# A change to a kernel

A Trainium2 kernel in Tile. Each change is traced through the code before it is run; then its result is given, and at the end why.

## The inputs

From the reference program:

~~~python
D_MODEL = 1024
BATCH = 1
SEQ = 1024
DEPTH = 1
D_MIX = D_MODEL
D_POOL = D_MIX // 2
POOL_WINDOWS = (2, 4, 8, 16)
N_POOL_GROUPS = len(POOL_WINDOWS)
POOL_GROUP = D_POOL // N_POOL_GROUPS
HEAD_DIM = 64
D_ATTN = D_MIX - D_POOL
N_HEADS = D_ATTN // HEAD_DIM
N_KV_HEADS = 2
GQA_GROUP = N_HEADS // N_KV_HEADS
D_KV = N_KV_HEADS * HEAD_DIM
WINDOW = 128
BLOCK = 128
IN_WIDTHS = (D_POOL, D_POOL, D_ATTN, D_KV, D_KV, D_ATTN)
D_IN = sum(IN_WIDTHS)
EPS = 1e-6
NEG_INF = -1e30
CHUNK = 64
Q_BLOCK = 128
H_FOX = 8
H_CHK = 8
W_FOX = H_FOX * HEAD_DIM
W_CHK = H_CHK * HEAD_DIM
LEFT_CHUNKS = 8
MAX_REL = 128
N_REL = 2 * MAX_REL + 1
N_BRANCH = 2
D_FF = 4 * D_MODEL
NEG = -1e30
N_IN = 3 * W_FOX + H_FOX + 3 * W_CHK + N_BRANCH * D_MODEL
SPLITS = tuple(np.cumsum([W_FOX, W_FOX, W_FOX, H_FOX, W_CHK, W_CHK, W_CHK]).tolist())
_drawn_inputs = setup_inputs
def setup_inputs(seed=0):
    out = dict(first_inputs(seed))
    for name, value in second_inputs(seed + 1).items():
        if name != "x":
            out[name + "_2"] = value
    return out
def setup_inputs(seed=0):
    import zlib
    import numpy as np
    out = dict(_drawn_inputs(seed))
    spreads = {}
    factors = {'attn_sinks': 5.432,
     'norm1_2': 8.0,
     'rel_bias_2': 3.264,
     'norm2_2': 3.597,
     'final_norm_2': 2.673}
    for name, (base, spread) in spreads.items():
        noise = np.random.default_rng([zlib.crc32(name.encode()), seed]).standard_normal(out[name].shape)
        drawn = base * np.exp(spread * noise) if base else spread * noise
        out[name] = __import__('jax').numpy.asarray(drawn.astype(out[name].dtype))
    for name, factor in factors.items():
        out[name] = (out[name] * factor).astype(out[name].dtype)
    return out
~~~

## The kernel

This version passes the check below. Parts that the changes do not touch are left out, as marked.

~~~python
import heapq
import math
from collections import deque
from contextlib import ExitStack
import concourse.bass as bass
import concourse.tile as tile
from concourse import mybir
from concourse.masks import make_identity
from concourse._compat import with_exitstack
F32 = mybir.dt.float32
F32R = mybir.dt.float32r
I32 = mybir.dt.int32
AF = mybir.ActivationFunctionType
ALU = mybir.AluOpType
PSUM = bass.MemoryType.PSUM
S = 1024
D = 1024
KT = 8
NEG = -1e30
EPS = 1e-6
NU = 95
class Emit:
    def __init__(self, ctx, tc, a):
        self.tc, self.nc, self.a = tc, tc.nc, a
        pool = lambda n, b, **kw: ctx.enter_context(tc.tile_pool(name=n, bufs=b, **kw))
        self.cp = pool("const", 1)
# ... lines 27 to 36 stand in the diff
        self.pending = {}
    def at(self, dt, fn, tag=None):
        self.seq += 1
        heapq.heappush(self.heap, (self.t + dt, self.seq, fn, tag))
        if tag is not None:
            self.pending[tag] = (self.t + dt, self.seq)
    def _pop(self):
        _, q, fn, tag = heapq.heappop(self.heap)
        if tag is not None and self.pending.get(tag, (0, 0))[1] == q:
            del self.pending[tag]
        fn()
    def need(self, tag):
        while tag in self.pending:
            self._pop()
    def flush(self):
        while self.heap:
            self._pop()
    def pe(self, ns):
        self.t += ns
        while self.heap and self.heap[0][0] <= self.t:
            self._pop()
    def u(self, dt=F32, name="u"):
        return self.up.tile([128, 512], dt, name=name, tag="u")
    def row(self, name="r"):
        return self.sp.tile([128, 1040], F32, name=name, tag="r")
    def stat(self, n=4, name="st"):
        return self.st.tile([128, 8], F32, name=name, tag="st")
    def mmt(self):
        return self.mmp.tile([128, 512], F32, name="mm", tag="mm")
    def mm(self, out, lhsT, rhs, start, stop):
# ... lines 67 to 72 left out
    def hi(self, out, in_):
        self.nc.scalar.copy(out, in_)
    def lo(self, out, in0, hi, eng=None):
        (eng or self.nc.vector).tensor_tensor(out=out, in0=in0, in1=hi.bitcast(F32), op=ALU.subtract)
    def rstd(self, ss, n=1):
        p = self.nc.gpsimd
        y = self.stat(name="ry")[:, 0:n]
        p.tensor_scalar(out=y, in0=ss, scalar1=1.0 / D, scalar2=EPS, op0=ALU.mult, op1=ALU.add)
        p.tensor_tensor(out=y, in0=y, in1=self.mhalf[:, 0:n], op=ALU.pow)
        return y
class Weights:
# ... lines 84 to 87 left out
    def add(self, name, halves):
        self.index[name] = len(self.specs)
        self.specs.append((name, halves))
    def _dma(self):
        i = self.n_dma
        self.n_dma += 1
        tiles = []
        for src, k in self.specs[i][1]:
            r = self.e.u(name="wr")
            self.e.nc.sync.dma_start(out=r.rearrange("p (k f) -> p k f", k=k), in_=src)
            tiles.append(r)
        self.raw[i] = tiles
    def want(self, i_split, i_dma):
        n = len(self.specs)
        while self.n_dma <= min(max(i_dma, i_split), n - 1):
            self._dma()
        while self.n_split <= min(i_split, n - 1):
# ... lines 105 to 107 left out
            for r in self.raw.pop(i):
# ... lines 109 to 111 left out
                out.append((h, l))
            self.parts[self.specs[i][0]] = out
    def get(self, name, ahead=None):
        i = self.index[name]
        a = self.ahead_split if ahead is None else ahead
        self.want(i + a, i + max(a, self.ahead_dma))
        return self.parts[name]
    def pop(self, name):
        return self.parts.pop(name)
class Filler:
    def __init__(self, items):
        self.items = deque(items)
        self.done = set()
        self.cur = None
    def step(self):
        while True:
            if self.cur is None:
                if not self.items:
                    return None
                key, fn = self.items.popleft()
                self.cur = (key, fn())
            try:
                return next(self.cur[1])
# ... lines 135 to 140 stand in the diff
            if d is None:
                return
            ns -= d
    def ensure(self, keys):
        for k in keys:
            while k not in self.done:
                if self.step() is None:
                    assert k in self.done, k
        self.pump(0)
def run(gen):
    for _ in gen:
        pass
class Group:
    def __init__(self, e, kind, h, G, needs=()):
        self.e, self.kind, self.h, self.G, self.needs = e, kind, h, G, needs
        self.qs = list(range(4 * G, 4 * G + 4))
        back = {"swa": 1, "fox": 7, "chk": 4}[kind]
        self.k0 = {i: max(0, i - back) for i in self.qs}
        cols = {}
        for i in self.qs:
            for kb in range(self.k0[i], i + 1):
                cols.setdefault(kb, []).append(i)
        if kind == "chk" and G == 1:
            self.kbs = [3, 4, 2, 5, 1, 6, 0, 7]
        else:
# ... lines 166 to 171 stand in the diff
def block_kernel(ctx: ExitStack, tc: tile.TileContext, a: dict):
    e = Emit(ctx, tc, a)
    nc = e.nc
    W = Weights(e)
    ctx.enter_context(tc.manual_schedule())
    V, ACT, POOL, SY = nc.vector, nc.scalar, nc.gpsimd, nc.sync
    x_d, out_d = a["x"][0], a["out"][0]
    w_in, w_in2 = a["w_in"][0], a["w_in_2"][0]
# ... lines 180 to 186 left out
    W.add("k", colunit(w_in, 1536))
    W.add("v", colunit(w_in, 1664))
    W.add("q0", colunit(w_in, 1024))
    for p in range(4):
        W.add(f"ag{p}", colunit(w_in, 1792 + 128 * p))
        if p < 3:
            W.add(f"q{p + 1}", colunit(w_in, 1024 + 128 * (p + 1)))
        W.add(f"u{p}", colunit(w_in, 128 * p))
        W.add(f"pg{p}", colunit(w_in, 512 + 128 * p))
    for ch in range(2):
        for j in range(4):
            W.add(f"wo{ch}{j}", [rowhalf(a["w_out"][0], kt, ch) for kt in (2 * j, 2 * j + 1)])
    W.add("va0", colunit(w_in2, 1024, 256))
    W.add("ka0", colunit(w_in2, 512))
    W.add("qa0", colunit(w_in2, 0))
    fill2 = []
    for p in range(8):
        nm, c = ("a", 0) if p < 4 else ("c", 1544)
        pn, cn = ("a", 0) if p + 1 < 4 else ("c", 1544)
        if p + 1 < 8:
            fill2 += [(f"k{pn}{(p + 1) % 4}", cn + 512 + 128 * ((p + 1) % 4), "k"),
                      (f"q{pn}{(p + 1) % 4}", cn + 128 * ((p + 1) % 4), "q")]
        if p == 1:
            fill2.append(("va1", 1024 + 256, "v"))
        if p == 3:
            fill2.insert(len(fill2) - 2, ("vc0", 1544 + 1024, "v"))
        if p == 5:
            fill2.append(("vc1", 1544 + 1024 + 256, "v"))
        for j in range(2):
            fill2.append((f"g{2 * p + j}", 3080 + 128 * (2 * p + j), "g"))
    for name, c, kind in fill2:
        W.add(name, colunit(w_in2, c, 256 if kind == "v" else 128))
    for j in range(8):
        wa, wb = a["w_branch_a_2"][0], a["w_branch_b_2"][0]
        W.add(f"ab{j}", [(w[:, j * 128:(j + 1) * 128].rearrange("(k p) f -> p k f", p=128), 4) for w in (wa, wb)])
    for ch in range(2):
        for j in range(4):
            W.add(f"wp{ch}{j}", [rowhalf(a["w_out_2"][0], kt, ch) for kt in (2 * j, 2 * j + 1)])
    for c in range(8):
        for f in range(4):
            W.add(f"up{c}{f}", colunit(w_up, c * 512 + f * 128))
        for f in range(4):
            W.add(f"dn{c}{f}", [rowhalf(w_down, 4 * c + f, ch) for ch in range(2)])
    cp = e.cp
    xrows = []
    def load_x(t, eng):
        r = e.row("x")
        eng.dma_start(out=r[:, 0:D], in_=x_d[t * 128:(t + 1) * 128, :])
        return r
    xr = {t: load_x(t, SY if t % 2 == 0 else ACT) for t in range(4)}
    W.want(-1, 1)
    gains = cp.tile([128, 3, 8], F32, name="gains")
    for i, n in enumerate(("norm_pre", "norm1_2", "norm2_2")):
# ... lines 240 to 249 left out
    POOL.memset(e.mhalf, -0.5)
    zr = cp.tile([128, 128], F32R, name="zr")
    POOL.memset(zr.bitcast(F32), 0.0)
    def load_consts():
        SY.dma_start(out=sinks, in_=a["attn_sinks"].to_broadcast([128, 8]))
        SY.dma_start(out=dist, in_=a["c_dist"])
        SY.dma_start(out=ratio, in_=a["c_ratio"])
        SY.dma_start(out=pscale, in_=a["pool_scale"][0].rearrange("(k p) -> p k", p=128))
        SY.dma_start(out=fb, in_=a["forget_bias_2"].rearrange("o h -> h o"))
        V.tensor_scalar(out=pscale, in0=pscale, scalar1=0.5, scalar2=None, op0=ALU.mult)
        V.tensor_scalar(out=nsinks, in0=sinks, scalar1=-1.0, scalar2=None, op0=ALU.mult)
    def sumsq(src, acc):
        j = e.ssp.tile([128, 1024], F32, name="junk", tag="S")
        n = src.shape[-1]
        ACT.activation(j[:, 0:n], src, AF.Square, accum_out=acc)
    hT = {}
    def transpose_half(half, xs, gi, key):
        for k in range(KT):
            ps = e.tp.tile([128, 512], F32, name="tp", tag="T")
            for j in range(4):
                e.tr(ps[:, j * 128:(j + 1) * 128], xs[4 * half + j][:, k * 128:(k + 1) * 128], ident)
# ... lines 271 to 274 left out
            def f(ps=ps, h=h, l=l, g=g):
                V.scalar_tensor_tensor(out=l, in0=ps, scalar=g, in1=h.bitcast(F32), op0=ALU.mult, op1=ALU.subtract)
            e.at(500, f, (key, half, k))
            yield 436.0
# ... lines 279 to 282 left out
    def g_T(name, half, key, evac, pop=False, ahead=None):
        parts = W.get(name, ahead)
        ps = e.mmt()
        for k in range(KT):
            wh, wl = parts[k // 4]
            c = slice((k % 4) * 128, (k % 4) * 128 + 128)
            e.need((key, half, k))
            h, l = hT[key, half, k]
            e.mm(ps, wh[:, c], h, k == 0, False)
            e.mm(ps, wh[:, c], l, False, False)
            e.mm(ps, wl[:, c], h, False, k == KT - 1)
            yield 650.0
# ... lines 295 to 297 left out
    def unit(name, key, evac):
        yield from g_T(name, 0, key, evac)
        yield from g_T(name, 1, key, evac, pop=True)
# ... lines 301 to 308 left out
    def split(src, key=None, dt=0.0, store=None, eng=None):
# ... lines 310 to 329 left out
    def k_evac2(kind, p):
        def evac(ps, half):
            kl = e.u(F32R, "kl")
            for j in range(2):
# ... lines 334 to 339 left out
                def f(kh=kh, r=r, j=j):
                    o = slice(64 * (1 - j), 64 * (1 - j) + 64)
                    ACT.copy(kh[o], ps[r])
                    V.tensor_tensor(out=kl[r], in0=ps[r], in1=kh[r].bitcast(F32), op=ALU.subtract)
                e.at(600 + 400 * j, f, ("k", kind, h, half))
        return evac
    def k_evac1(ps, half):
        for j in range(2):
# ... lines 348 to 351 left out
            ACT.copy(kh[0:64], ps[r])
            def f(kh=kh, kl=kl, r=r, j=j):
                ACT.copy(kh[64:128], ps[r])
                V.tensor_tensor(out=kl[0:64], in0=ps[r], in1=kh[0:64].bitcast(F32), op=ALU.subtract)
            e.at(600 + 400 * j, f, ("k", "swa", j, half))
    vT = {}
    def v_evac1(ps, half):
        t = e.u(name="vT")
        ACT.copy(t, ps)
        vT[half] = t
    def v_finish1(half):
        ps = e.tp.tile([128, 512], F32, name="tp", tag="T")
# ... lines 364 to 366 left out
        for j in range(2):
            v = e.u(F32R, "v")
            vv = v.rearrange("p (a d) -> p a d", d=128)
            src = ps[:, j * 256:(j + 1) * 256].rearrange("p (a d) -> p a d", d=64)
            ACT.copy(vv[:, :, 0:64], src)
            def f(vv=vv, src=src):
                V.tensor_tensor(out=vv[:, :, 64:128], in0=src, in1=vv[:, :, 0:64].bitcast(F32), op=ALU.subtract)
            e.at(500, f, ("v", "swa", half))
# ... lines 375 to 377 left out
        yield 436.0
    def g_V(kind, g, t, last):
        name = f"v{kind[0] if kind == 'chk' else 'a'}{g}"
        parts = W.get(name)
        half, c = t // 4, slice((t % 4) * 128, (t % 4) * 128 + 128)
        ps = e.mmt()
        for k in range(KT):
            wh, wl = parts[k // 2]
            cc = slice((k % 2) * 256, (k % 2) * 256 + 256)
            e.need(("h1", half, k))
            h, l = hT["h1", half, k]
            e.mm(ps[:, 0:256], h[:, c], wh[:, cc], k == 0, False)
            e.mm(ps[:, 0:256], h[:, c], wl[:, cc], False, False)
            e.mm(ps[:, 0:256], l[:, c], wh[:, cc], False, k == KT - 1)
            yield 327.0
# ... lines 393 to 396 left out
        src = ps[:, 0:256].rearrange("p (a d) -> p a d", d=64)
        ACT.copy(vv[:, :, 0:64], src)
        def f():
            V.tensor_tensor(out=vv[:, :, 64:128], in0=src, in1=vv[:, :, 0:64].bitcast(F32), op=ALU.subtract)
        e.at(600, f, ("v", kind, g, t))
        for j in range(4):
            Vt[kind, 4 * g + j, t] = v[:, j * 128:(j + 1) * 128]
    def unit_V(kind, g):
        for t in range(8):
            yield from g_V(kind, g, t, t == 7)
    cb, cT = {}, [None]
    def fox_D(g, i):
        h, w = g.h, (i + 1) * 128
        if (h not in cb):
            cb[h] = [e.u(name="cb") for _ in range(2)]
            for j in range(2):
                SY.dma_start(out=cb[h][j], in_=a["c_d"][h:h + 1, j * 512:(j + 1) * 512].to_broadcast([128, 512]))
        d = e.u(name="sb") if g.G == 0 else e.row("sb")
# ... lines 415 to 418 left out
        POOL.affine_select(out=d[:, w - 128:w], in_=d[:, w - 128:w], pattern=[[-1, 128]], compare_op=ALU.is_ge,
# ... lines 420 to 423 left out
    def att_A(g, j):
        kind, h, i = g.kind, g.h, g.qs[j]
# ... lines 426 to 431 left out
        ps = e.ssp.tile([128, 1024], F32, name="S", tag="S")
        e.need(("q", kind, h, i // 4))
# ... lines 434 to 436 left out
        for half in range(2):
# ... lines 438 to 440 left out
            e.need(("k", kind, hk, half))
            c = slice(lo - 512 * half, hi - 512 * half)
            e.mm(ps[:, lo:hi], q, KH[kind, hk, half][:, c], True, False)
            e.mm(ps[:, lo:hi], q[rows], KL[kind, hk, half][:, c], False, True)
# ... lines 445 to 451 left out
        else:
            d = e.row("sb") if w > 512 else e.u(name="sb")
# ... lines 454 to 459 left out
        def f1():
            V.tensor_tensor_reduce(out=d[:, 0:w], in0=ps[:, k0:k1], in1=b, op0=ALU.add, op1=ALU.min,
                                   scale=sc, scalar=3e38, accum_out=nm)
            if kind == "swa":
                V.tensor_tensor(out=nm, in0=nm, in1=nsinks[:, h:h + 1], op=ALU.min)
        def f2():
            ACT.activation(d[:, 0:w], d[:, 0:w], AF.Exp, bias=nm, scale=-1.0, accum_out=g.sm[:, j:j + 1])
            if kind == "swa":
                ACT.activation(g.rc[:, 4 + j:5 + j], nm, AF.Exp, bias=sinks[:, h:h + 1], scale=1.0)
        def f3():
            s = g.sm[:, j:j + 1]
            if kind == "swa":
# ... lines 472 to 484 stand in the diff
        e.need(("pt", kind, h, g.G, kb))
        if n == 0:
            g.O = e.op.tile([128, 512], F32, name="O", tag="O")
            if kind == "swa":
                e.mm(g.O, zr, KH["swa", 0, 0], True, False)
        hk, vk = (h // 4, ("v", "swa", kb // 4)) if kind == "swa" else (h, ("v", kind, h // 4, kb))
        e.need(vk)
        v = Vt[kind, hk, kb]
        last = n == g.nb - 1
        e.mm(g.O[:, c], v, pth[:, c], n == 0 and kind != "swa", False)
        e.mm(g.O[:, c], v, ptl[:, c], False, last)
        if last:
            o_done(g)
    def att_B(g, n, lag=2):
        kb = g.kbs[n]
        kind, h = g.kind, g.h
        qs = g.cols[kb]
        ps = e.tp.tile([128, 512], F32, name="tp", tag="T")
        for i in qs:
            e.need(("p", kind, h, i))
            o = (kb - g.k0[i]) * 128
            e.tr(ps[:, (i % 4) * 128:(i % 4) * 128 + 128], g.sb[i][:, o:o + 128], ident)
        c = slice((qs[0] % 4) * 128, (qs[-1] % 4) * 128 + 128)
# ... lines 508 to 513 stand in the diff
        if n == g.nb - 1:
            g.sb.clear()
    def o_done(g):
        kind, h, G = g.kind, g.h, g.G
        p, j = h // 2, h % 2
        if (kind, p, G) not in OT:
            OT[kind, p, G] = e.u(name="oT")
        dst = OT[kind, p, G]
        tmp = e.u(name="otmp")
        O = g.O
        def f1():
            ACT.copy(tmp[0:64], O[64:128])
        def f2():
            V.tensor_tensor(out=dst[64 * j:64 * j + 64], in0=O[0:64], in1=tmp[0:64], op=ALU.add)
            if j == 1:
# ... lines 529 to 534 stand in the diff
            na = 4 if g else 0
            nb = prev.nb if prev else 0
# ... lines 537 to 543 stand in the diff
                    order.append(("B", ib))
# ... lines 545 to 567 stand in the diff
        ss = e.stat(name="ss")
        for j, t in enumerate(ts):
            xt = xr[t][:, 0:D]
            if j % 2 == 0:
                sumsq(xt, ss[:, j:j + 1])
            else:
                jn = e.ssp.tile([128, 1024], F32, name="junk", tag="S") if False else e.row("junk")[:, 0:D]
                V.scalar_tensor_tensor(out=jn, in0=xt, scalar=1.0, in1=xt, op0=ALU.mult, op1=ALU.mult,
                                       accum_out=ss[:, j:j + 1])
        r = e.rstd(ss[:, 0:len(ts)], len(ts))
        for j, t in enumerate(ts):
            xt = xr[t][:, 0:D]
            if j % 2 == 0:
                V.tensor_scalar(out=xt, in0=xt, scalar1=r[:, j:j + 1], scalar2=None, op0=ALU.mult)
            else:
                ACT.activation(xt, xt, AF.Copy, scale=r[:, j:j + 1])
    prep_x(range(4))
    W.want(0, 2)
    for t in (4, 5):
        xr[t] = load_x(t, SY)
    load_consts()
    run(transpose_half(0, xr, 0, "h0"))
    for t in (6, 7):
        xr[t] = load_x(t, SY)
    qsc = [[2.0 ** (2 * p + j - 2) for j in range(2)] for p in range(4)]
    run(g_T("k", 0, "h0", k_evac1))
    prep_x(range(4, 8))
    run(transpose_half(1, xr, 0, "h0"))
    run(g_T("v", 0, "h0", v_evac1))
    run(g_T("q0", 0, "h0", q_evac("swa", 0, qsc[0], False)))
    run(g_T("k", 1, "h0", k_evac1, pop=True))
    run(v_finish1(0))
    run(g_T("v", 1, "h0", v_evac1, pop=True))
    run(g_T("q0", 1, "h0", q_evac("swa", 0, qsc[0], False), pop=True))
    run(v_finish1(1))
    pw = {}
    def load_pw():
        r = e.u(name="wr")
        SY.dma_start(out=r.rearrange("p (g f) -> p g f", g=4), in_=a["pool_w"][0].rearrange("g p f -> p g f"))
        h, l = e.u(F32R, "pwh"), e.u(F32R, "pwl")
        e.at(3000, lambda: (e.hi(h, r), e.lo(l, r, h, POOL)), "pw")
        pw["h"], pw["l"] = h, l
    load_pw()
    yT, sg_a, sg_p, pooled = {}, {p: {} for p in range(4)}, {p: {} for p in range(4)}, {}
    ut = {}
    def u_evac(g):
        def evac(ps, half):
            if half == 0:
                ut[g] = e.row("u")
                POOL.memset(ut[g][:, 0:16], 0.0)
            ACT.copy(ut[g][:, 16 + 512 * half:528 + 512 * half], ps)
            if half == 1:
                e.at(800, lambda: pool_sums(g), ("pool", g))
        return evac
    def pool_sums(g):
        src = ut.pop(g)
        cur, w, n = src, 2 << g, 1
        while n < w:
            nxt = e.row("s")
            a0 = 2 * n - 1
            V.tensor_tensor(out=nxt[:, a0:1040], in0=cur[:, a0:1040], in1=cur[:, a0 - n:1040 - n], op=ALU.add)
            cur = nxt
            n *= 2
        V.tensor_tensor(out=cur[:, 16:32], in0=cur[:, 16:32], in1=ratio[:, 16 * g:16 * g + 16], op=ALU.mult)
        V.scalar_tensor_tensor(out=cur[:, 16:1040], in0=cur[:, 16:1040], scalar=1.0 / w, in1=src[:, 16:1040],
                               op0=ALU.mult, op1=ALU.subtract)
        for half in range(2):
            pooled[g, half] = split(cur[:, 16 + 512 * half:528 + 512 * half], ("pl", g, half), 0.0, eng=POOL)
    def pool_out(g):
        e.need("pw")
        e.need(("pool", g))
        for half in range(2):
            e.need(("pl", g, half))
# ... lines 641 to 643 left out
            e.mm(ps, pw["h"][:, c], ph, True, False)
            e.mm(ps, pw["h"][:, c], pl, False, False)
            e.mm(ps, pw["l"][:, c], ph, False, True)
            yield 650.0
            e.need((f"pg{g}", half))
            sg = sg_p[g].pop(half)
            y = e.u(name="y")
            def f(ps=ps, sg=sg, y=y):
                V.scalar_tensor_tensor(out=y, in0=ps, scalar=pscale[:, g:g + 1], in1=sg, op0=ALU.mult, op1=ALU.mult)
            e.at(50, f)
            yT[g, half] = split(y, ("y", g, half), 700.0, eng=POOL)
    def pair_done(kind, p, G):
        o = OT.pop((kind, p, G))
        if kind == "swa":
            e.need((f"ag{p}", G))
            sg = sg_a[p].pop(G)
            V.scalar_tensor_tensor(out=o, in0=o, scalar=0.5, in1=sg, op0=ALU.mult, op1=ALU.mult)
            yT[4 + p, G] = split(o, ("y", 4 + p, G), 600.0)
            if G == 1:
# ... lines 663 to 665 left out
        else:
            pair_done2(kind, p, G, o)
    items = []
    for p in range(4):
        items.append((f"ag{p}", lambda p=p: unit(f"ag{p}", "h0", silu_evac(sg_a[p], f"ag{p}"))))
        if p < 3:
            items.append((f"q{p + 1}", lambda p=p: unit(f"q{p + 1}", "h0", q_evac("swa", p + 1, qsc[p + 1], False))))
        items.append((f"u{p}", lambda p=p: unit(f"u{p}", "h0", u_evac(p))))
        items.append((f"pg{p}", lambda p=p: unit(f"pg{p}", "h0", silu_evac(sg_p[p], f"pg{p}"))))
        if p > 0:
            items.append((f"po{p - 1}", lambda p=p: pool_out(p - 1)))
    groups = [Group(e, "swa", 2 * p + j, G, (f"q{p}",) if p and j == 0 and G == 0 else ())
              for p in range(4) for j in range(2) for G in range(2)]
    for g in groups:
        if g.h % 2 == 1:
# ... lines 681 to 687 stand in the diff
    e.flush()
    KH.clear(), KL.clear(), Vt.clear(), pts.clear()
    run(pool_out(3))
    drop_h("h0")
    def n_group(ps, lhs, half, t, wparts, kts, ch=None):
        c = slice((t % 4) * 128, (t % 4) * 128 + 128)
        n = len(kts)
        for i, k in enumerate(kts):
            h, l = lhs[k, half]
            wh, wl = wparts[k]
            e.mm(ps, h[:, c], wh, i == 0, False)
# ... lines 699 to 706 stand in the diff
        wp = {}
        for j in range(4):
            parts = W.get(f"wo{ch}{j}", 3 - j)
            wp[2 * j], wp[2 * j + 1] = parts
            W.pop(f"wo{ch}{j}")
        base = W.index[f"wo{ch}3"]
        for t in range(8):
            if ch == 0:
                W.want(base + min(4, (t + 1) // 2 + 0), base + 6)
            else:
                W.want(base + min(3, t // 2), base + min(4, t // 2 + 1))
            for k in wo_order:
                e.need(("y", k, t // 4))
# ... lines 720 to 726 stand in the diff
            ssy[t] = e.stat(name="ssy")
            ACT.copy(y0[t], ps)
            e.at(600, lambda: sumsq(y0[t], ssy[t][:, 0:1]))
            return
# ... lines 731 to 754 stand in the diff
                V.tensor_scalar(out=xs[:, 512 * j:512 * j + 512], in0=xt[j], scalar1=r, scalar2=None, op0=ALU.mult)
# ... lines 756 to 775 stand in the diff
                e.need((tagk, t))
            yield from transpose_half(half, src, gi, key)
# ... lines 778 to 785 stand in the diff
        SY.dma_start(out=r[:, 0:64].rearrange("p (k f) -> p k f", k=8),
                     in_=w_in2[:, 1536:1544].rearrange("(k p) f -> p k f", p=128))
        ws = [e.u(F32R, "wf") for _ in range(2)]
        for j, w in enumerate(ws):
# ... lines 790 to 803 stand in the diff
            e.mm(ps, w, l, False, k == KT - 1)
            yield 436.0
        c = slice(512 * half, 512 * half + 512)
        if half == 0:
            ft["f"], ft["t"] = e.row("f"), e.row("ft")
        f, t = ft["f"], ft["t"]
        ACT.copy(t[0:8, c], ps[32:40])
        def fn():
            V.scalar_tensor_tensor(out=f[0:8, c], in0=ps[0:8], scalar=fb, in1=t[0:8, c], op0=ALU.add, op1=ALU.add)
        e.at(700, fn, ("f", half))
    def decay():
        e.need(("f", 1))
        f, t = ft.pop("f"), ft.pop("t")
        b = e.row("fu")
        f8, t8, b8 = f[0:8, 0:S], t[0:8, 0:S], b[0:8, 0:S]
        ACT.activation(t8, f8, AF.Abs)
        ACT.activation(t8, t8, AF.Exp, scale=-1.0)
        V.tensor_scalar(out=f8, in0=f8, scalar1=0.0, scalar2=None, op0=ALU.min)
        V.tensor_scalar(out=b8, in0=t8, scalar1=1.0, scalar2=None, op0=ALU.add)
        def f1():
            c = e.row("fc")
            c8 = c[0:8, 0:S]
            V.scalar_tensor_tensor(out=t8, in0=b8, scalar=-1.0, in1=t8, op0=ALU.add, op1=ALU.subtract)
            ACT.activation(c8, b8, AF.Ln)
            V.tensor_tensor(out=f8, in0=f8, in1=t8, op=ALU.add)
            V.tensor_tensor(out=f8, in0=f8, in1=c8, op=ALU.subtract)
            V.memset(t8, 1.0)
            V.tensor_tensor_scan(out=c8, data0=t8, data1=f8, initial=0.0, op0=ALU.mult, op1=ALU.add)
            SY.dma_start(out=a["c_d"], in_=c8)
            ft["c"] = c
        def f2():
            c = ft.pop("c")
            ps = e.tp.tile([128, 512], F32, name="tp", tag="T")
            for i in range(8):
                e.nc.tensor.transpose(ps[:, 8 * i:8 * i + 8], c[0:8, i * 128:(i + 1) * 128], ident[0:8, 0:8])
            cT[0] = cp.tile([128, 64], F32, name="cT")
            V.tensor_copy(cT[0], ps[:, 0:64])
        e.at(3500, f1)
# ... lines 842 to 853 stand in the diff
    decay()
    for t in range(4, 8):
        run(g_V("fox", 0, t, t == 7))
    run(g_T("ka0", 1, "h1", k_evac2("fox", 0), pop=True))
    run(g_T("qa0", 1, "h1", ev["q"]("fox", 0), pop=True))
    def bias_setup():
        r = e.row("rb")
        SY.dma_start(out=r[0:8, 127:383], in_=a["rel_rev"][:, 0:256])
        V.tensor_copy(r[0:8, 0:127], r[0:8, 127:128].to_broadcast([8, 127]))
        SY.dma_start(out=a["e_d"], in_=r[0:8, 0:383])
        for h in range(8):
            SY.dma_start(out=a["k_d"][h].rearrange("(q c) -> q c", c=383), in_=a["e_d"][h:h + 1, :].to_broadcast([128, 383]))
    def bias_load(h):
        b = e.row("bias")
        SY.dma_start(out=b[:, 384:640],
                     in_=a["k_d"][h, 127:127 + 382 * 128].rearrange("(q c) -> q c", c=382)[:, 0:256])
        bias_of[h] = b
        e.at(4000, lambda: (
            V.tensor_copy(b[:, 0:384], b[:, 384:385].to_broadcast([128, 384])),
            POOL.memset(b[64:128, 0:64], NEG),
            POOL.memset(b[0:64, 576:640], NEG),
        ), ("bias", h))
    def g_evac(n):
        def evac(ps, half):
            g = e.u(name="g")
            ACT.activation(g, ps, AF.Tanh, scale=0.5)
            e.at(700, lambda: SY.dma_start(out=a["g_d"][n, half], in_=g), ("g", n, half))
        return evac
    ob = {}
    def pair_done2(kind, p, G, o):
        if kind == "fox":
            SY.dma_start(out=a["o_d"][p, G], in_=o)
        else:
            ob[p, G] = o
        if G == 1:
# ... lines 889 to 898 left out
    for name, c, kd in fill2:
        kind = "fox" if name[1:2] == "a" else "chk"
        if kd == "g":
            items.append((name, lambda name=name: unit(name, "h1", g_evac(int(name[1:])))))
        elif kd == "v":
            items.append((name, lambda name=name, kind=kind: unit_V(kind, int(name[2:]))))
        else:
            p = int(name[2:])
            items.append((name, lambda name=name, kind=kind, p=p, kd=kd: unit(name, "h1", ev[kd](kind, p))))
    groups = []
    for kind, l in (("fox", "a"), ("chk", "c")):
        for p in range(4):
            for j in range(2):
                for G in range(2):
                    nd = ()
                    if j == 0 and G == 0 and not (kind == "fox" and p == 0):
                        nd = (f"k{l}{p}", f"q{l}{p}", f"v{l}{p // 2}") if not (kind == "fox" and p < 2) else (f"k{l}{p}", f"q{l}{p}")
                    groups.append(Group(e, kind, 2 * p + j, G, nd))
# ... lines 917 to 929 stand in the diff
            if g.G == 0 and g.h not in bias_of:
                bias_load(g.h)
            if g.G == 1 and g.h + 1 < 8:
                bias_load(g.h + 1)
            e.need(("bias", g.h))
            if g.G == 0 and g.h:
# ... lines 936 to 943 stand in the diff
    e.flush()
    drop_h("h1")
    oT = {}
    orow = {}
    def oa_load():
        for p in range(4):
            for G in range(2):
                orow[p, G] = e.u(name="oa")
                SY.dma_start(out=orow[p, G], in_=a["o_d"][p, G])
# ... lines 953 to 959 left out
    def g_load(j):
        for half in range(2):
            for b in range(2):
                gt[b, j, half] = e.u(name="gl")
                SY.dma_start(out=gt[b, j, half], in_=a["g_d"][8 * b + j, half])
    def merge():
        g_load(0)
        for j in range(8):
            if j < 7:
                g_load(j + 1)
            parts = W.get(f"ab{j}", 1 if j < 5 else 4)
            for half in range(2):
                ps2 = []
                for b in range(2):
                    ps = e.mmt()
                    wh, wl = parts[b]
                    for k in range(4):
                        c = slice(k * 128, k * 128 + 128)
                        h, l = oT[4 * b + k, half]
                        e.mm(ps, wh[:, c], h, k == 0, False)
                        e.mm(ps, wh[:, c], l, False, False)
                        e.mm(ps, wl[:, c], h, False, k == 3)
                        yield 650.0
                    g = gt.pop((b, j, half))
                    e.at(50, lambda ps=ps, g=g: V.scalar_tensor_tensor(out=g, in0=g, scalar=1.0, in1=ps,
                                                                       op0=ALU.add, op1=ALU.mult))
                    ps2.append(g)
                ga, gb = ps2
                e.at(800, lambda ga=ga, gb=gb: POOL.tensor_tensor(out=ga, in0=ga, in1=gb, op=ALU.add))
                mT[j, half] = split(ga, ("m", j, half), 2300.0)
# ... lines 990 to 996 stand in the diff
    def out2(ch):
        wp = {}
        for t in range(2):
            x2_load(ch, t)
        for j in range(4):
            parts = W.get(f"wp{ch}{j}", 3 - j)
            wp[2 * j], wp[2 * j + 1] = parts
            W.pop(f"wp{ch}{j}")
        base = W.index[f"wp{ch}3"]
        for t in range(8):
            if t + 2 < 8:
                x2_load(ch, t + 2)
            W.want(base + min(4 if ch == 0 else 3, (t + 1) // 2), base + min(5, (t + 1) // 2 + 1))
            for k in range(8):
                e.need(("m", k, t // 4))
            ps = e.mmt()
            yield from n_group(ps, mT, t // 4, t, wp, range(8))
            out2_evac(ch, t, ps)
    def out2_evac(ch, t, ps):
        xt = x2[t, ch]
        if ch == 0:
            ss2[t] = e.stat(name="ss2")
        ss = ss2[t]
        e.at(50, lambda: V.scalar_tensor_tensor(out=xt, in0=ps, scalar=0.5, in1=xt, op0=ALU.mult, op1=ALU.add))
# ... lines 1021 to 1035 stand in the diff
        def evac(ps, half):
            r = e.row("r")
            h, l = e.u(F32R, "fh"), e.u(F32R, "fl")
            r0, r1 = r[:, 0:512], r[:, 512:1024]
            ACT.activation(r0, ps, AF.Relu)
            hid[f, half] = (h, l)
            e.at(600, lambda: V.tensor_tensor(out=r1, in0=r0, in1=r0, op=ALU.mult))
            e.at(1300, lambda: e.hi(h, r1))
            e.at(1900, lambda: e.lo(l, r1, h), ("hid", f, half))
        return evac
    gfin = {}
    def down(c):
        last = c == 7
        wp = {}
        for f in range(4):
            wp[f] = W.get(f"dn{c}{f}", 3 - f)
            W.pop(f"dn{c}{f}")
        base = W.index[f"dn{c}3"]
        for t in range(8):
            W.want(base + (t + 1) // 4, base + (t + 1) // 4 + 2)
            for f in range(4):
                e.need(("hid", f, t // 4))
            for ch in range(2):
                ps = e.mmt()
                yield from n_group(ps, hid, t // 4, t, {f: wp[f][ch] for f in range(4)}, range(4))
                xt = x2[t, ch]
                e.at(50, lambda ps=ps, xt=xt: V.tensor_tensor(out=xt, in0=ps, in1=xt, op=ALU.add))
                if last:
                    if ch == 0:
                        ss2[t] = e.stat(name="ss3")
                    e.at(800, lambda xt=xt, t=t, ch=ch: sumsq(xt, ss2[t][:, ch:ch + 1]))
# ... lines 1067 to 1073 stand in the diff
                        V.scalar_tensor_tensor(out=xt, in0=xt, scalar=r, in1=gfin["g"][:, 512 * j:512 * j + 512],
                                               op0=ALU.mult, op1=ALU.mult)
                        SY.dma_start(out=out_d[t * 128:(t + 1) * 128, 512 * j:512 * j + 512], in_=xt)
                e.at(1700, fin)
    for c in range(8):
        evs = [up_evac(f) for f in range(4)]
        if c == 0:
            for f in range(3):
                run(g_T(f"up{c}{f}", 0, "h2", evs[f], ahead=max(0, 2 - f)))
            run(th(1, xs2, 2, "h2", "xs2")())
            for f in range(3):
                run(g_T(f"up{c}{f}", 1, "h2", evs[f], pop=True, ahead=2))
            run(g_T(f"up{c}3", 0, "h2", evs[3], ahead=3))
            run(g_T(f"up{c}3", 1, "h2", evs[3], pop=True, ahead=4))
        else:
            for f in range(4):
                run(g_T(f"up{c}{f}", 0, "h2", evs[f], ahead=min(4, f + 1)))
                run(g_T(f"up{c}{f}", 1, "h2", evs[f], pop=True, ahead=min(4, f + 2)))
        if c == 7:
            drop_h("h2")
            gfin["g"] = e.row("gf")
            SY.dma_start(out=gfin["g"][:, 0:D], in_=a["final_norm_2"].unsqueeze(0).to_broadcast([128, D]))
        run(down(c))
    e.flush()
_INS = ["x", "w_in", "pool_w", "pool_scale", "attn_sinks", "w_out", "norm_pre", "norm_post", "norm1_2", "w_in_2",
        "forget_bias_2", "w_branch_a_2", "w_branch_b_2", "w_out_2", "norm2_2", "w_up_2",
        "w_down_2", "final_norm_2"]
def kernel(**inputs):
# ... lines 1102 to 1117 left out
    a["out"] = nc.dram_tensor("out_0", (1, S, D), F32, kind="ExternalOutput").ap()
    for n, shape in (("x1_d", (S, D)), ("g_d", (16, 2, 128, 512)), ("o_d", (4, 2, 128, 512)), ("c_d", (8, S)),
# ... lines 1120 to 1125 left out
~~~

## The check

Each version is built for the chip and then run in the instruction-level simulator with its race detector on. The run must end, and the outputs must be finite and agree with the reference within bounds. A version can fail by a data race, a semaphore race, a deadlock, NaN or inf, wrong values, a read of memory that it has not written, or a refusal by the build. The simulator fills memory that was never written with NaN and refuses most reads of bytes that still belong to an earlier tile. Tile gives a tile its slot at its first write; tiles of one tag take their slots in the order in which the code first writes them, while other ready work may be reordered; a deadlock over slots is found when the kernel is built. The race detector takes semaphore waits and drains, with what follows from them, as order. Queue order serves between TensorE's matmuls and transposes, except in the row-tile case below; on another engine it does not order a compute instruction's write after an earlier compute instruction's read, whatever the distance. It also counts as data races, when nothing orders them, two engines on one PSUM bank and 32-partition quadrant, reads included; two matmuls from different row tiles of one tiling mode into one bank and quadrant; and two Pool instructions in which different Q7 cores both read or both write the same 16 partitions, the cores being counted from each operand's start partition. A wait on an engine's compute instruction covers its earlier compute instructions. Most reads of SBUF or PSUM bytes last written under another tensor's name are refused, padding included.

## Change 1, to the kernel above

~~~diff
--- before.py
+++ after.py
@@ -27,10 +27,10 @@
         self.up = pool("half", NU)
         self.sp = pool("row", 6)
         self.st = pool("stat", 12)
-        self.mmp = pool("mm", 3, space=PSUM)
+        self.mmp = pool("mm", 2, space=PSUM)
         self.ssp = pool("ss", 1, space=PSUM)
         self.tp = pool("tp", 2, space=PSUM)
-        self.op = pool("oo", 1, space=PSUM)
+        self.op = pool("oo", 2, space=PSUM)
         self.t = 0.0
         self.seq = 0
         self.heap = []
@@ -135,6 +135,9 @@
             except StopIteration:
                 self.done.add(self.cur[0])
                 self.cur = None
+    def until(self, e, t):
+        while e.t < t and self.step() is not None:
+            pass
     def pump(self, ns):
         while ns > 0:
             d = self.step()
@@ -166,6 +169,7 @@
             self.kbs = sorted(cols)
         self.cols = cols
         self.sb = {}
+        self.ready = {}
         self.nb = len(self.kbs)
         self.na = 4
 @with_exitstack
@@ -472,13 +476,16 @@
                 V.tensor_tensor(out=s, in0=s, in1=g.rc[:, 4 + j:5 + j], op=ALU.add)
             V.reciprocal(g.rc[:, j:j + 1], s)
             V.tensor_scalar(out=d[:, 0:w], in0=d[:, 0:w], scalar1=g.rc[:, j:j + 1], scalar2=None, op0=ALU.mult)
-        L = w * 1.1 + 400
-        e.at(100, f1)
-        e.at(100 + L, f2)
-        e.at(200 + 2 * L, f3, ("p", kind, h, i))
-        if i == g.qs[-1] and g.G == 1:
-            pass
+        t1 = 100
+        t2 = t1 + w * 1.04 + 300
+        t3 = t2 + w * 0.83 + 400
+        e.at(t1, f1)
+        e.at(t2, f2)
+        e.at(t3, f3, ("p", kind, h, i))
+        est["S"] = e.t + t2 + 300
+        g.ready[i] = e.t + t3 + w * 0.52 + 600
     pts = deque()
+    est = {"S": 0.0, "T": deque([0.0, 0.0]), "O": deque([0.0, 0.0])}
     def att_PV():
         g, n, pth, ptl, c, kb = pts.popleft()
         kind, h = g.kind, g.h
@@ -508,6 +515,8 @@
         pth, ptl = e.u(F32R, "pth"), e.u(F32R, "ptl")
         e.at(50, lambda: e.hi(pth[:, c], ps[:, c]))
         e.at(700, lambda: e.lo(ptl[:, c], ps[:, c], pth[:, c]), ("pt", kind, h, g.G, kb))
+        est["T"].append(e.t + 2000)
+        est["T"].popleft()
         pts.append((g, n, pth, ptl, c, kb))
         if len(pts) > lag:
             att_PV()
@@ -529,6 +538,8 @@
                 pair_done(kind, p, G)
         e.at(100, f1)
         e.at(800, f2, ("o", kind, p, G, j))
+        est["O"].append(e.t + 2000)
+        est["O"].popleft()
     def steps(groups):
         prev = None
         for g in list(groups) + [None]:
@@ -537,7 +548,7 @@
             order = []
             ia = ib = 0
             while ia < na or ib < nb:
-                if ib >= nb or (ia < na and ia * (nb + 0.0) <= (ib + 0.0) * na * 0.8):
+                if ib >= nb or (ia < na and ia * nb <= ib * na * 1.25):
                     order.append(("A", ia))
                     ia += 1
                 else:
@@ -545,23 +556,22 @@
                     ib += 1
             for w, n in order:
                 if w == "A":
-                    if n == 0:
-                        yield g.needs
-                    else:
-                        yield ()
+                    yield (g.needs if n == 0 else ()), est["S"]
                     att_A(g, n)
                 else:
-                    yield ()
+                    t = max([prev.ready[i] for i in prev.cols[prev.kbs[n]]] + [est["T"][0]])
+                    if n == 2:
+                        t = max(t, est["O"][0])
+                    yield (), t
                     att_B(prev, n)
             prev = g
         while pts:
-            yield ()
+            yield (), e.t + 1500
             att_PV()
-    def weave(groups, filler, total):
-        n = sum(4 + g.nb for g in groups) + 2
-        each = total / n
-        for needs in steps(groups):
+    def weave(groups, filler, each):
+        for needs, t in steps(groups):
             filler.ensure(needs)
+            filler.until(e, t)
             filler.pump(each)
     SUM = {}
     def prep_x(ts):
@@ -681,7 +691,7 @@
             g.needs = g.needs + (f"ag{g.h // 2}",)
     fl = Filler(items)
     W.ahead_split = 1
-    weave(groups, fl, 15 * 10400.0 * 0.93)
+    weave(groups, fl, 700.0)
     W.ahead_split = 4
     while fl.step() is not None:
         pass
@@ -699,8 +709,9 @@
             e.mm(ps, h[:, c], wl, False, False)
             e.mm(ps, l[:, c], wh, False, i == n - 1)
             yield 650.0
-    gpost = e.row("gp")
-    SY.dma_start(out=gpost[:, 0:D], in_=a["norm_post"].to_broadcast([128, D]))
+    gpost = [e.u(name="gp") for _ in range(2)]
+    for j in range(2):
+        SY.dma_start(out=gpost[j], in_=a["norm_post"][:, 512 * j:512 * j + 512].to_broadcast([128, 512]))
     y0, ssy = {}, {}
     wo_order = [4, 5, 6, 0, 1, 2, 7, 3]
     def out1(ch):
@@ -720,7 +731,7 @@
             ps = e.mmt()
             yield from n_group(ps, yT, t // 4, t, wp, wo_order)
             out1_evac(ch, t, ps)
-    x1s, xs1 = {}, {}
+    xs1, xs_t = {}, {}
     def out1_evac(ch, t, ps):
         if ch == 0:
             y0[t] = e.u(name="y0")
@@ -731,24 +742,22 @@
         xt = [e.u(name="x1") for _ in range(2)]
         for j in range(2):
             SY.dma_start(out=xt[j], in_=x_d[t * 128:(t + 1) * 128, 512 * j:512 * j + 512])
-        y1 = e.u(name="y1")
         ss = ssy.pop(t)
         ya = y0.pop(t)
         sumsq(ps, ss[:, 1:2])
-        ACT.copy(y1, ps)
         def f1():
-            V.tensor_tensor(out=ss[:, 2:3], in0=ss[:, 0:1], in1=ss[:, 1:2], op=ALU.add)
+            y1 = e.u(name="y1")
+            POOL.tensor_tensor(out=ss[:, 2:3], in0=ss[:, 0:1], in1=ss[:, 1:2], op=ALU.add)
             r = e.rstd(ss[:, 2:3])
-            for j, y in enumerate((ya, y1)):
-                V.scalar_tensor_tensor(out=y, in0=y, scalar=r, in1=gpost[:, 512 * j:512 * j + 512],
-                                       op0=ALU.mult, op1=ALU.mult)
-                POOL.tensor_tensor(out=xt[j], in0=xt[j], in1=y, op=ALU.add)
+            for j, (src, y) in enumerate(((ps, y1), (ya, ya))):
+                V.scalar_tensor_tensor(out=y, in0=src, scalar=r, in1=gpost[1 - j], op0=ALU.mult, op1=ALU.mult)
+                V.tensor_tensor(out=xt[1 - j], in0=xt[1 - j], in1=y, op=ALU.add)
         def f2():
             for j in range(2):
                 SY.dma_start(out=a["x1_d"][t * 128:(t + 1) * 128, 512 * j:512 * j + 512], in_=xt[j])
                 sumsq(xt[j], ss[:, 3 + j:4 + j])
         def f3():
-            V.tensor_tensor(out=ss[:, 5:6], in0=ss[:, 3:4], in1=ss[:, 4:5], op=ALU.add)
+            POOL.tensor_tensor(out=ss[:, 5:6], in0=ss[:, 3:4], in1=ss[:, 4:5], op=ALU.add)
             r = e.rstd(ss[:, 5:6])
             xs = e.row("xs")
             for j in range(2):
@@ -756,20 +765,22 @@
             xs1[t] = xs
         e.at(700, f1)
         e.at(4500, f2)
-        e.at(6200, f3, ("xs", t))
+        e.at(7200, f3, ("xs", t))
+        xs_t[t] = e.t + 9000
     run(out1(0))
-    def interleave(main, at_steps):
-        side = []
-        for i, d in enumerate(main):
-            if i in at_steps:
-                side.append(at_steps[i]())
-            if side:
-                try:
-                    next(side[0])
-                except StopIteration:
-                    side.pop(0)
-        for g in side:
-            run(g)
+    def interleave(main, side, start, every):
+        side, n = side(), 0
+        for _ in main:
+            t = start()
+            if side is not None and t is not None and e.t >= t:
+                n += 1
+                if n % every == 0:
+                    try:
+                        next(side)
+                    except StopIteration:
+                        side = None
+        if side is not None:
+            run(side)
     def th(half, src, gi, key, tagk):
         def g():
             for t in range(4 * half, 4 * half + 4):
@@ -778,8 +789,6 @@
             for t in range(4 * half, 4 * half + 4):
                 src.pop(t)
         return g
-    interleave(out1(1), {8 * 5 + 4: th(0, xs1, 1, "h1", "xs")})
-    yT.clear()
     fw = {}
     def load_f():
         r = e.u(name="wr")
@@ -790,14 +799,19 @@
             POOL.memset(w.bitcast(F32), 0.0)
             wv = w.rearrange("p (k f) -> p k f", k=4)
             rv = r[:, 32 * j:32 * j + 32].rearrange("p (k f) -> p k f", k=4)
-            ACT.copy(wv[:, :, 0:8], rv)
-            V.tensor_tensor(out=wv[:, :, 32:40], in0=rv, in1=wv[:, :, 0:8].bitcast(F32), op=ALU.subtract)
+            e.at(4000, lambda wv=wv, rv=rv: ACT.copy(wv[:, :, 0:8], rv))
+            e.at(5000, lambda wv=wv, rv=rv: V.tensor_tensor(out=wv[:, :, 32:40], in0=rv, in1=wv[:, :, 0:8].bitcast(F32),
+                                                            op=ALU.subtract), ("wf", j))
         fw["w"] = ws
+    load_f()
+    interleave(out1(1), th(0, xs1, 1, "h1", "xs"), lambda: xs_t.get(3), 1)
+    yT.clear()
     ft = {}
     def g_f(half):
         ps = e.mmt()
         for k in range(KT):
             e.need(("h1", half, k))
+            e.need(("wf", k // 4))
             h, l = hT["h1", half, k]
             w = fw["w"][k // 4][:, (k % 4) * 128:(k % 4) * 128 + 128]
             e.mm(ps, w, h, k == 0, False)
@@ -842,12 +856,10 @@
         e.at(12000, f2, "decay")
     qa_sc = [0.125, 0.125]
     ev = {"k": k_evac2, "q": lambda kind, p: q_evac(kind, p, qa_sc, True)}
-    load_f()
     run(g_f(0))
     for t in range(4):
         run(g_V("fox", 0, t, False))
     run(g_T("ka0", 0, "h1", k_evac2("fox", 0)))
-    run(interleave_gen := iter(()))
     run(th(1, xs1, 1, "h1", "xs")())
     run(g_T("qa0", 0, "h1", ev["q"]("fox", 0)))
     run(g_f(1))
@@ -917,13 +929,6 @@
     fl = Filler(items)
     e.need("decay")
     bias_setup()
-    orig_A = att_A
-    def weave2(groups, filler, total):
-        n = sum(4 + g.nb for g in groups) + 2
-        each = total / n
-        for needs in steps(groups):
-            filler.ensure(needs)
-            filler.pump(each)
     base_A = att_A
     def att_A_chk(g, j):
         if g.kind == "chk" and j == 0:
@@ -936,8 +941,7 @@
                 bias_of.pop(g.h - 1, None)
         base_A(g, j)
     att_A = att_A_chk
-    tot = sum(20800.0 if kd == "v" else 10400.0 for _, _, kd in fill2)
-    weave2(groups, fl, tot * 0.97)
+    weave(groups, fl, 700.0)
     W.ahead_split = 1
     while fl.step() is not None:
         pass
@@ -990,7 +994,7 @@
             W.pop(f"ab{j}")
     run(merge())
     oT.clear()
-    x2, ss2, xs2 = {}, {}, {}
+    x2, ss2, xs2, xs2_t = {}, {}, {}, {}
     def x2_load(ch, t):
         x2[t, ch] = e.u(name="x2")
         SY.dma_start(out=x2[t, ch], in_=a["x1_d"][t * 128:(t + 1) * 128, ch * 512:(ch + 1) * 512])
@@ -1021,15 +1025,16 @@
         e.at(800, lambda: sumsq(xt, ss[:, ch:ch + 1]))
         if ch == 1:
             def f3():
-                V.tensor_tensor(out=ss[:, 2:3], in0=ss[:, 0:1], in1=ss[:, 1:2], op=ALU.add)
+                POOL.tensor_tensor(out=ss[:, 2:3], in0=ss[:, 0:1], in1=ss[:, 1:2], op=ALU.add)
                 r = e.rstd(ss[:, 2:3])
                 xs = e.row("xs")
                 for j in range(2):
                     V.tensor_scalar(out=xs[:, 512 * j:512 * j + 512], in0=x2[t, j], scalar1=r, scalar2=None, op0=ALU.mult)
                 xs2[t] = xs
             e.at(1700, f3, ("xs2", t))
+            xs2_t[t] = e.t + 4500
     run(out2(0))
-    interleave(out2(1), {8 * 5: th(0, xs2, 2, "h2", "xs2")})
+    interleave(out2(1), th(0, xs2, 2, "h2", "xs2"), lambda: xs2_t.get(3), 1)
     mT.clear()
     hid = {}
     def up_evac(f):
@@ -1067,7 +1072,7 @@
             if last:
                 def fin(t=t):
                     ss = ss2.pop(t)
-                    V.tensor_tensor(out=ss[:, 2:3], in0=ss[:, 0:1], in1=ss[:, 1:2], op=ALU.add)
+                    POOL.tensor_tensor(out=ss[:, 2:3], in0=ss[:, 0:1], in1=ss[:, 1:2], op=ALU.add)
                     r = e.rstd(ss[:, 2:3])
                     for j in range(2):
                         xt = x2[t, j]
~~~

### Trace

1. The diff, hunk by hunk.
 - Pools: PSUM "mm" goes from 3 to 2 buffers and "oo" from 1 to 2.
 - `Filler.until` is added, along with `Group.ready`, a dict of numbers.
 - `att_A`: the delays of `f2` and `f3` change; `est` and `g.ready` are recorded.
 - `att_B` and `o_done` record `est`.
 - `steps`: ratio 0.8 becomes 1.25, and pairs are yielded.
 - `weave`: fixed 700 per step plus `until`; `weave2` is removed.
 - `gpost`: one row tile becomes two tiles of tag "u".
 - `out1_evac`: `f1` reads `ps` in PSUM; [128,1] adds move to Pool; `f3` runs at 7200.
 - `interleave` starts by time. `load_f` moves before `out1(1)`, with delayed copies tagged `("wf", j)`.
 - `out2` and `fin`: small adds move to Pool.

2. PSUM total. A [128,512] F32 tile is one 2 KiB bank, and `ss` at [128,1024] takes two. Before: 3+2+2+1 = 8. After: 2+2+2+2 = 8. The Trainium skill gives eight banks per partition, so the pools fit.

3. Can two "mm" slots deadlock in the long groups? A third tile's first write is safe if every access of the first tile is already emitted. `g_T` runs eight steps of 650, or 5200 ns, and the printed deferred reads are at most `600 + 400 * j` = 1000. `g_V` takes 8 × 327 = 2616 against 600. `g_f` reads at 700, and a 2616 ns `g_V` follows. `merge` and `down` take 2600 per tile against 50. `out2` takes 5200 against 50. In `out1(1)`, tile t is read at 700 and tile t+2 begins 5200 later. All these close by count.

4. The short user is `pool_out`, with one 650 ns triple per half. Item order puts `pg{p}` directly before `po{p-1}`. The last evacuation of `pg{p}` holds slot A; half 0 of `pool_out` takes B; half 1 needs a slot about 650 ns later. If `silu_evac` reads `ps` later than 650 ns, that read is emitted after a write that may need its slot. The three-slot version had room here. The `e.need((f"pg{g}", half))` in that loop names the earlier group and does not pop it. The body of `silu_evac` is left out. An attention step may fall between the halves and add time, but need not. This stays open.

5. `out1_evac` operands. At j=0, `src` is `ps`, columns 512:1024, paired with `gpost[1]` and `xt[1]`. At j=1, `ya` is paired with `gpost[0]` and `xt[0]`. The columns agree. `scalar_tensor_tensor` has one PSUM tensor input, which VectorE may take. `y1` is first written by that instruction. The Pool adds act on `ss`, an SBUF stat tile, so GpSimd never touches PSUM. `ss` columns 0 and 1 are written by `sumsq` before `f1`: column 0 in the first pass, column 1 directly.

6. `load_f`: `POOL.memset` covers all of `w`, then the copy writes columns 0:8 at 4000 and the subtract writes 32:40 at 5000. `g_f` calls `e.need(("wf", k // 4))` before its first matmul on either tile. That pops everything earlier in time, the copy included. The lambdas bind `wv` and `rv` as defaults, and `j` in the tag is evaluated at the call. No early read arises.

7. Row slots, six. In `out1(1)`, `xs` rows 0..3 are live when transposes begin at evac(3)+9000, about step 46 of 64. They run one per step and end at step 53, about 37900 ns. Row 4 arrives near 33200, giving five, and row 5 near 39700, after the first four are read. Row 6 arrives near 47000, also after the first four are read. Then `g_f(0)` takes two rows beside `xs` 4..7: six. Moving `gpost` out of this tag helps. In chk G=1 there are four `sb` rows of w=640 plus two bias rows, six, and G=0 of the next head uses "u" tiles, so the new ratio adds none.

8. The order ratio. For nb=8, na=4 the test `ia * nb <= ib * na * 1.25` admits A at ib = 0, 2, 4, 5, then B to the end. For nb=4 it is ib = 0, 1, 2, 3; for nb=5 likewise. So two A steps are adjacent only across the first two groups, where `prev` is None and then the second group starts. There the filler holds items, and `until(est["S"])` advances past `f1` at +100, so the single S slot is free by emission. Under 0.8 and nb=8 the last A came after all B and met the next group's A; that adjacency is gone.

9. `prev.ready[i]` exists for every i, since all four A steps of `prev` ran in its own pass. `est["O"]` is consulted at n == 2, where lag 2 first issues `att_PV` with n == 0. Two O slots with `f1`/`f2` at 100 and 800 are looser than one.

10. Does faster filler overrun the 95 "u" slots? `pump(700)` spends 650, then another 650: two steps. The former `each` was 374400 × 0.97 / 322 = 1128 in the second weave and 145080 / 138 = 1051 in the first, also two steps. For `g_V` it is three steps against four. `until` seldom adds: after A, a B with two 650 ns filler steps takes about 1600 to 2200 ns, against `est["S"]` near 1765 at w=1024. Tile liveness hardly moves. In `out1(1)` at t=6, a generous count is 32 yT + 16 wo + 16 split + 2 raw + 2 y0 + 6 x1 + 1 y1 + 2 gpost + 2 wf + 16 h1 = 95, no more than the 95 slots, and the 16 yT tiles of half 0 are already read by then.

11. Tail with an empty filler: `until` and `pump` both return, and time advances by matmuls only. The pace of step 10 means the tail existed before at similar length, and the last group's eight B steps are unaffected by the ratio. An A there is followed by a B whose transposes take 109 ns or more, past the 100 of `f1`.

12. `weave` now serves both loops, and `att_A = att_A_chk` rebinds the cell that `steps` reads. `xs_t`, `xs2_t` and `est` are assigned before their first use. `interleave` drains the rest with `run(side)`, so no transpose is lost.

13. Weighing. No printed line gives wrong values, an unwritten read or an illegal operand. The riskiest new access is the first write of `pool_out` half 1 in step 4. A slot deadlock there depends on an unprinted delay above about 650 ns. The next is `ps` read in `f1`, closed by 700 against 5200. The forecast is a pass, with a deadlock over slots as the main alternative.

Verdict before the run: it passes the check (chance of passing: 66 in 100).

### Result

The version passed the check.

## Why change 1 passed

A near version deadlocked:

~~~text
DeadlockException: Deadlock detected!
Tile xs_4033 (needed by I-4034, InstTensorScalarPtr from kernel.py::764) is waiting for a slot of tag 'r' of pool 'row' (bufs=6); all of that tag's slots are held by gp_3254, xs_3720, xs_3773, xs_3834, xs_3887, xs_3965.
Tile tp_4076 (needed by I-4077, InstMatmult from kernel.py::71) is waiting for a slot of tag 'T' of pool 'tp' (bufs=2); all of that tag's slots are held by tp_4037, tp_4061.
If the tiles on a line above must be live at the same time, raise bufs= for their tag or give some of them another tag.
  line 1127, in kernel: with _tile.TileContext(nc) as tc:
~~~

From that version to this one:

~~~diff
--- before.py
+++ after.py
@@ -710,6 +710,7 @@
             e.mm(ps, l[:, c], wh, False, i == n - 1)
             yield 650.0
-    gpost = e.row("gp")
-    SY.dma_start(out=gpost[:, 0:D], in_=a["norm_post"].to_broadcast([128, D]))
+    gpost = [e.u(name="gp") for _ in range(2)]
+    for j in range(2):
+        SY.dma_start(out=gpost[j], in_=a["norm_post"][:, 512 * j:512 * j + 512].to_broadcast([128, 512]))
     y0, ssy = {}, {}
     wo_order = [4, 5, 6, 0, 1, 2, 7, 3]
@@ -750,6 +751,5 @@
             r = e.rstd(ss[:, 2:3])
             for j, (src, y) in enumerate(((ps, y1), (ya, ya))):
-                g = gpost[:, 512 * (1 - j):512 * (1 - j) + 512]
-                V.scalar_tensor_tensor(out=y, in0=src, scalar=r, in1=g, op0=ALU.mult, op1=ALU.mult)
+                V.scalar_tensor_tensor(out=y, in0=src, scalar=r, in1=gpost[1 - j], op0=ALU.mult, op1=ALU.mult)
                 V.tensor_tensor(out=xt[1 - j], in0=xt[1 - j], in1=y, op=ALU.add)
         def f2():
@@ -805,5 +805,5 @@
         fw["w"] = ws
     load_f()
-    interleave(out1(1), th(0, xs1, 1, "h1", "xs"), lambda: xs_t.get(3), 2)
+    interleave(out1(1), th(0, xs1, 1, "h1", "xs"), lambda: xs_t.get(3), 1)
     yT.clear()
     ft = {}
@@ -1035,5 +1035,5 @@
             xs2_t[t] = e.t + 4500
     run(out2(0))
-    interleave(out2(1), th(0, xs2, 2, "h2", "xs2"), lambda: xs2_t.get(3), 2)
+    interleave(out2(1), th(0, xs2, 2, "h2", "xs2"), lambda: xs2_t.get(3), 1)
     mT.clear()
     hid = {}
~~~

The place most likely to break was tag "r", `self.sp = pool("row", 6)`, while `out1(1)` makes one `xs` row per t and the transposes must release four of them.

The near version's message shows it: all six slots are held by `gp_3254` and five `xs` tiles. A further `xs` (`xs_4033`) waits for a slot, and a `tp` tile waits behind two `tp` tiles. There `gpost = e.row("gp")` kept one row through `out1(1)`, and `interleave(..., 2)` advanced the transposes only on every second step. The sixth `xs` therefore came to its first write, and waited, before the rows of the first half had been read to the end; likely the cycle runs through the in-order Vector work and the two "T" slots.

In this version `gpost` is `[e.u(name="gp") for _ in range(2)]`, so all six row slots serve `xs`. With `every` equal to 1, `transpose_half` needs about nine steps of `out1(1)`, about one t, so rows 0 to 3 are read before a seventh row is needed. The deciding rule comes from the message: a tile waits while all slots of its tag are held. Which of the two edits alone suffices is not run.

On a chip. No chip run of this version is shown, and a pass in the simulator leaves that open.

The trace in hindsight. The forecast was right. Step 7 decided it: it counted the six row slots through `out1(1)` and noted that moving `gpost` out of the tag helps. Step 10's "two steps" per pump is right. Its "Tile liveness hardly moves" and the generous 95 of 95 rest partly on left-out split lines. Step 4 was left open because `silu_evac` is not printed; the build settles that no slot deadlock arises there. Step 8 is loosely worded: "So two A steps are adjacent only across the first two groups" holds only if it takes in the first group itself, which has `prev` None and `nb` 0, so that its four A steps are adjacent among themselves and to the first A of the second group.

To carry over. When a change alters how fast a side generator is advanced, count the slots of each tag it releases at the step where the main loop next writes that tag, including long-lived tiles such as a gain row in the same tag.
